# A change to a kernel

A Trainium2 kernel in raw Bass. Each change is traced through the code before it is run; then its result is given, and at the end why.

## The inputs

From the reference program:

~~~python
D_MODEL = 1024
BATCH = 1
SEQ = 512
DEPTH = 2
N_MIXERS = 2
S5_GROUP = 16
S5_GROUPS = D_MODEL // S5_GROUP
S5_STATE = 64
N_HEADS = 16
HEAD_DIM = D_MODEL // N_HEADS
IDX_HEADS = 8
IDX_DIM = 64
TOPK_MAX = 256
Q_BLOCK = 128
ROPE_THETA = 10000.0
D_FF = ((8 * D_MODEL // 3 + 255) // 256) * 256
N_S5 = (DEPTH + 1) // 2
N_DSA = DEPTH // 2
DSA_PROJ = 3 * D_MODEL + IDX_HEADS * IDX_DIM + IDX_DIM + IDX_HEADS
EPS = 1e-6
DEPTH_2 = 1
HEAD_DIM_2 = 64
MEM_LEN = 256
NORM_EPS = 1e-6
NEG = -1e30
SCALE = HEAD_DIM_2 ** -0.5
A_HEADS = 4
A_CONFIGS = ((128, 1), (512, 4), (2048, 16))
B_HEADS = 4
SB_BLOCK = 128
C_HEADS = 4
C_KV_HEADS = 2
C_WINDOW = 128
D_HEADS = 4
MOBA_BLOCK = 256
MOBA_TOPK = 3
MOBA_QCHUNK = 16
BAND_BLOCK = 128
REL_BUCKETS = 32
REL_MAX_DIST = 2048
A_BIAS_LO = 0
C_BIAS_LO = A_HEADS
D_BIAS_LO = A_HEADS + C_HEADS
REL_HEADS = A_HEADS + C_HEADS + D_HEADS
X_HEADS = 4
X_HEAD_DIM = 64
X_W = X_HEADS * X_HEAD_DIM
X_SCALE = X_HEAD_DIM ** -0.5
def setup_inputs(seed=0):
    out = dict(first_inputs(seed))
    for name, value in second_inputs(seed + 1).items():
        if name != "x":
            out[name + "_2"] = value
    return out
def setup_inputs(seed=0):
    import zlib
    import numpy as np
    out = dict(_drawn_inputs(seed))
    spreads = {}
    factors = {'s5_lambda_re': 8.0,
     'dsa_q_norm': 8.0,
     'dsa_k_norm': 8.0,
     'g_mix_2': 3.471,
     'g_group_2': 4.552,
     'sinks_2': 8.0,
     'g_cross_2': 8.0,
     'g_mem_2': 8.0,
     'g_mlp_2': 4.118,
     'g_final_2': 2.745}
    for name, (base, spread) in spreads.items():
        noise = np.random.default_rng([zlib.crc32(name.encode()), seed]).standard_normal(out[name].shape)
        drawn = base * np.exp(spread * noise) if base else spread * noise
        out[name] = jnp.asarray(drawn.astype(out[name].dtype))
    for name, factor in factors.items():
        out[name] = (out[name] * factor).astype(out[name].dtype)
    return out
~~~

## The kernel

This version passes the check below. Parts that the changes do not touch are left out, as marked.

~~~python
from collections import namedtuple
from contextlib import ExitStack
import numpy as np
import concourse.bass as bass
from concourse import mybir
F32 = mybir.dt.float32
F32R = mybir.dt.float32r
I32 = mybir.dt.int32
ALU = mybir.AluOpType
ACT = mybir.ActivationFunctionType
AX = mybir.AxisListType
P = 128
S = 512
# ... lines 14 to 46 left out
Part = namedtuple("Part", "pairs widths ends first last")
def packed(packs):
    units = []
    for p, blocks in enumerate(packs):
        off = 0
        for block in blocks:
            units += [Unit(*u, p, half, off) for half, u in enumerate(block)]
            off += block[0][1].shape[1]
    of = [[t for t, u in enumerate(units) if u.pack == p] for p in range(len(packs))]
    tiles = range(1 + max(u.tile for u in units))
    return units, Part(of, [sum(units[t].k.shape[1] for t in ts if units[t].half == 0) for ts in of], [ts[-1] + 1 for ts in of],
                       [min(u.pack for u in units if u.tile == g) for g in tiles], [max(u.pack for u in units if u.tile == g) for g in tiles])
# ... lines 59 to 66 left out
def shape_constants():
    f = np.float32
    row, col = np.arange(P)[:, None], np.arange(P)[None, :]
    masks = np.stack([np.where(col <= row, 0, -NEG), col >= row, col < row], 1).astype(f)
# ... lines 71 to 115 left out
X_SOFT = 6 * KT
X_XQ = X_SOFT + 6
# ... lines 118 to 154 left out
def program(nc, w, out):
    with ExitStack() as ctx:
        def sem(name):
            return ctx.enter_context(nc.semaphore(name))
# ... lines 159 to 161 left out
        xT_hi = fixed("xT_hi", [P, KT, S], F32R)
# ... lines 163 to 201 left out
        region_at = {n: nc.lookup_mloc(t).addr for n, t in (
            ("arena", arena), ("spare", spare), ("x_hi", xT_hi), ("x_lo", xT_lo), ("w_hi", w_hi), ("w_lo", w_lo), ("raw", raw),
# ... lines 204 to 303 left out
        squares = [place(f"squares{n}", where, at * KB, [P, S]) for n, (where, at) in enumerate((
# ... lines 305 to 334 left out
        turned, x_hi_done, x_lo_done = sem("turned"), sem("x_hi_done"), sem("x_lo_done")
# ... lines 336 to 342 left out
        s5_pw, s5_pw_is, s5_ang, s5_sin = sem("s5_pw"), sem("s5_pw_is"), sem("s5_ang"), sem("s5_sin")
        s5_outa, s5_inw, s5_dec, s5_skip = sem("s5_outa"), sem("s5_inw"), sem("s5_dec"), sem("s5_skip")
        s5_turns, s5_cos, s5_cross, s5_grow, ld_dt, ld_kvv = (
            sem("s5_turns"), sem("s5_cos"), sem("s5_cross"), sem("s5_grow"), sem("ld_dt"), sem("ld_kvv"))
        s5_tab = [sem(f"s5_tab{n}") for n in range(TABS)]
        s5_lag, s5_lag_sb, s5_zero = sem("s5_lag"), sem("s5_lag_sb"), sem("s5_zero")
        s5_taps = [sem("s5_taps0"), sem("s5_taps1")]
        s5_int, s5_int_sb, s5_v, s5_rot, s5_w, s5_cz, s5_x, s5_x_sb, s5_y, s5_gelu = (
            sem("s5_int"), sem("s5_int_sb"), sem("s5_v"), sem("s5_rot"), sem("s5_w"), sem("s5_cz"), sem("s5_x"), sem("s5_x_sb"),
            sem("s5_y"), sem("s5_gelu"))
        x_final = sem("x_final")
        ld_qk, qk_tables = sem("ld_qk"), sem("qk_tables")
        head_sq_done, head_sin, head_added, head_rstd, head_done, q_rstd, key_scaled = (
            sem("head_sq_done"), sem("head_sin"), sem("head_added"), sem("head_rstd"), sem("head_done"), sem("q_rstd"), sem("key_scaled"))
        head_t, head_t_sb, key_cos = sem("head_t"), sem("head_t_sb"), sem("key_cos")
        ki_squared, key_sum = sem("ki_squared"), sem("key_sum")
        ki_sq, ki_rs, ki_done, ki_t, ki_t_sb = sem("ki_sq"), sem("ki_rs"), sem("ki_done"), sem("ki_t"), sem("ki_t_sb")
# ... lines 360 to 366 stand in the diff
        ld_bias, bias_row, bias_row_sb, bias_out, ld_bias_t = (
            sem("ld_bias"), sem("bias_row"), sem("bias_row_sb"), sem("bias_out"), sem("ld_bias_t"))
        grp_sum, grp_row, grp_sq, grp_rstd = sem("grp_sum"), sem("grp_row"), sem("grp_sq"), sem("grp_rstd")
        ld_mem, mem_sq, mem_rstd, ld_last = sem("ld_mem"), sem("mem_sq"), sem("mem_rstd"), sem("ld_last")
        mem_scale, mem_t, mem_t_sb, ld_kvw, kv_done, kv_sb, kv_out, ld_kv = (
            sem("mem_scale"), sem("mem_t"), sem("mem_t_sb"), sem("ld_kvw"), sem("kv_done"), sem("kv_sb"), sem("kv_out"), sem("ld_kv"))
        xq_sb = sem("xq_sb")
        block = ctx.enter_context(nc.Block())
        def f32(ap):
            return ap.bitcast(F32)
        def dsa_block(hp, b):
            mask = masks[:, 0, :] if b == 0 else chosen[:, BLK[b]:BLK[b] + P * (b + 1)]
            return [(qT[:, hp, P * b:P * b + P], kT[:, hp, 0:P * (b + 1)], mask, [v_dsa[:, k, HD * h:HD * h + HD] for k in range(b + 1)],
                     q_ss[:, b, h:h + 1], P * b, None, hp) for h in (2 * hp, 2 * hp + 1)]
        dsa_units, DSA_PART = packed(pack_order([[dsa_block(hp, b) for b in range(TB)] for hp in range(NH // 2)], True))
        def dsa_columns(x, g):
            return x[:, g, :], PS[:, 6 + g % 2, :]
        HYBRID = {"a": (0, 2, 0, v_ab, 0), "b": (4, 6, None, v_ab, 256), "c": (8, 10, 4, v_cd, 0), "d": (12, 14, 8, v_cd, 128)}
        def hybrid_block(group, hp, b):
            q_at, k_at, rel, v, v_at = HYBRID[group]
            first = max(0, b - 1) if group == "c" else 0
            block = []
            for i in range(2):
                h = KV_ORDER[2 * hp + i] if group == "c" else 2 * hp + i
                k_tile = 0 if group == "c" else hp
                v_cols = v_at + HD * (i if group == "c" else h)
                block.append((hqk[:, q_at + hp, P * b:P * b + P], hqk[:, k_at + k_tile, P * first:P * (b + 1)],
                              None if rel is None else bias[:, rel + h, 0:P * (b + 1 - first)][:, ::-1],
                              [v[:, k, v_cols:v_cols + HD] for k in range(first, b + 1)], -1.0, P * b, h if group == "c" else None,
                              2 * "acdb".index(group) + hp))
            return block
        def hybrid_blocks(group):
            return [[hybrid_block(group, hp, b) for b in range(TB)] for hp in range(2)]
        soft_units, SOFT_PART = packed(pack_order(hybrid_blocks("a")) + [[x[b], x[b + 2]] for x in hybrid_blocks("c") for b in range(2)]
# ... lines 401 to 406 stand in the diff
            return gains[:, 8 * KT + k:8 * KT + k + 1]
        def mem_block(hp, b):
            return [(qxT[:, hp, P * b:P * b + P], kxT[:, hp, :], None, [vx[:, m, HD * h:HD * h + HD] for m in range(2)], None, P * b, None, hp)
                    for h in (2 * hp, 2 * hp + 1)]
        mem_units, MEM_PART = packed([[mem_block(hp, b), mem_block(hp, b + 1)] for hp in range(2) for b in (0, 2)])
        def mem_columns(x, g):
            return x[:, g, :], PS[:, 6 + g, :]
        DSA_UNIT, SOFT_UNIT, MEM_UNIT = 0, 64, 112
        PARTS = {DSA_UNIT: DSA_PART, SOFT_UNIT: SOFT_PART, MEM_UNIT: MEM_PART}
        PACK_AT = {DSA_UNIT: 0, SOFT_UNIT: len(DSA_PART.pairs), MEM_UNIT: len(DSA_PART.pairs) + len(SOFT_PART.pairs)}
        def dots_of(u0, u):
            bank = 2 * ((u.pack + (u0 == MEM_UNIT)) % 2) + u.half
            return PS[:, bank, u.off:u.off + u.k.shape[1]]
        def probs_of(u, ring):
            return probs[:, (2 * u.pack + u.half) % ring, u.off:u.off + u.k.shape[1]]
        def turns_until(j0):
            return j0 - (KT if j0 > 3 * KT else 0) - (6 if j0 > X_SOFT else 0) - (2 if j0 > X_MEM else 0)
        HOUT_STEPS = [(j, s, tb, i) for j in range(2) for s in range(2) for i in range(2) for tb in range(TB)]
# ... lines 425 to 432 left out
        def head_slot(name):
            return DSA_SLOT + 3 + 2 * HEADS.index(name)
        def head_panel(name):
            return DSA_PANEL + 2 + HEADS.index(name)
# ... lines 437 to 439 left out
        def _(sp):
# ... lines 441 to 478 left out
            for j in range(4):
                for k in range(0, KT, 4):
# ... lines 481 to 483 left out
                    if g == 0:
# ... lines 485 to 491 left out
                        for b in range(NB):
# ... lines 493 to 497 left out
                            elif b >= 2:
# ... lines 499 to 614 left out
        def _(pool):
            steps = [0]
            def link(ins):
                ins.then_inc(p_step, 1)
                steps[0] += 1
                pool.wait_ge(p_step, steps[0])
# ... lines 621 to 649 left out
            def split_run(g0, n):
                for g in range(g0, g0 + n):
                    if g < SLOTS:
# ... lines 653 to 657 left out
                        pool.tensor_tensor(w_lo[:, g % 2, cols], raw[:, r % 2, cols], f32(w_hi[:, g % 2, cols]), ALU.subtract).then_inc(w_split, 1)
            def dn_split(cc, i):
                for half in range(DN_HALF):
                    hi, lo = dn_w(cc, i, half)
                    pool.wait_ge(dn_hi, 14 * cc + 2 * i + half + 1)
                    pool.tensor_tensor(lo, dn_raw_of(cc, dn_part(cc, half), *DN_QUARTER[dn_order(cc)[i]]), f32(hi),
                                       ALU.subtract).then_inc(dn_lo_pool, 1)
# ... lines 665 to 744 left out
            for name in HEADS[:5]:
                g, panel = head_slot(name), head_panel(name)
                if name == "v0":
                    query_rstd(0)
                    query_rstd(1)
                split_run(g + 2, 1)
                for tb in range(TB):
                    if tb == 2 and name != "k1":
                        split_run(g + 3, 1)
                    if name[0] == "q":
                        head_add(TB * (1 + int(name[1])) + tb)
                    if name[0] == "k":
                        n = TB * int(name[1]) + tb
                        if name == "k0":
                            head_add(3 * TB + n)
                        key_rstd(n, panel, tb)
                    if name == "v0" and tb >= 2:
                        query_rstd(tb)
# ... lines 763 to 770 stand in the diff
                            c = slice(e % STATS - 1, e % STATS + 1)
                            pool.wait_ge(col_prob, u0 + e + 1)
                            link(pool.tensor_tensor(row_sum[:, c], row_sum[:, c], sink_e[:, c], ALU.add))
                            pool.tensor_tensor(inv_sum[:, c], row_sum[:, c], minus_one[:, 0:1].broadcast_to([P, 2]), ALU.pow).then_inc(col_inv, 2)
                        continue
                    pool.wait_ge(col_prob, u0 + e + 1)
                    pool.tensor_tensor(inv_sum[:, c], row_sum[:, c], minus_one[:, 0:1], ALU.pow).then_inc(col_inv, 1)
            split_run(WO_SLOT, 1)
            invert_columns(dsa_units, DSA_UNIT)
            split_run(WO_SLOT + 1, 3)
            norm_rstd(2)
            split_run(WO_SLOT + 5, 1)
            ffn_split(1)
            split_run(HIN_SLOT + 2, HOUT_SLOT - HIN_SLOT - 1)
            invert_columns(soft_units, SOFT_UNIT)
            split_run(HOUT_SLOT + 1, 1)
            pool.wait_ge(grp_sq, 1)
            rsqrt(rstd[:, 16:32], ssq[:, 16:32], 16, 1.0 / 256).then_inc(grp_rstd, 1)
# ... lines 789 to 798 left out
        def _(act):
# ... lines 800 to 806 left out
            def link(ins):
                ins.then_inc(a_step, 1)
                steps[0] += 1
                act.wait_ge(a_step, steps[0])
# ... lines 811 to 925 left out
            def turn_hi(j0, n, gain=None, width=S, dst=xT_hi, view=None, banks=4, k0=0, order=range(KT), at=0):
                for n_th in range(k0, n):
                    k = order[n_th]
                    act.wait_ge(turned, turns_until(j0) + n_th + 1)
                    o, i = dst[:, k, 0:width], PS[:, (k + at) % banks, 0:width]
                    if view:
                        o, i = view(dst, k), turned_rows_of(PS, k)
                    act.activation(o, i, ACT.Copy, scale=1.0 if gain is None else gains[:, gain * KT + k:gain * KT + k + 1]).then_inc(x_hi_done, 1)
# ... lines 934 to 957 left out
            def half_hi(j0, gain, banks, i):
                act.wait_ge(turned, turns_until(j0) + i + 1)
                for q in range(2):
                    k, half = 2 * (i % 4) + q, slice(256 * (i // 4), 256 * (i // 4) + 256)
                    ins = act.activation(xT_hi[:, k, half], PS[:, banks[i], 256 * q:256 * q + 256], ACT.Copy,
                                         scale=gains[:, gain * KT + k:gain * KT + k + 1])
                ins.then_inc(x_hi_done, 1)
# ... lines 965 to 978 left out
            turn_hi(0, 2, view=chunk_view)
            gelu(NB - 2)
            states_out(NB - 1)
            turn_hi(0, 4, view=chunk_view, k0=2)
            gelu(NB - 1)
            turn_hi(0, 6, view=chunk_view, k0=4)
            round_run(1, 1)
            turn_hi(0, KT, view=chunk_view, k0=6)
# ... lines 987 to 1048 left out
            def last_odd(cc, h):
                hi, e = hs_of(cc)[0][:, DN_PAIRS[cc] - 1, :, :], DN_TAILS.index(cc)
# ... lines 1051 to 1065 left out
            def ffn_act(layer):
                g0, t0, c0 = FFN_SLOT[layer], FFN_TILE[layer], FFN_CHUNK[layer]
                last = c0 + FFN_DN - 1
                for j in range(FT):
# ... lines 1070 to 1084 left out
                    elif j % 2:
# ... lines 1086 to 1123 left out
            def head_square(name, tb):
                n = TB * ("q0", "q1", "k0", "k1").index(name) + tb
# ... lines 1126 to 1209 left out
            def sink_exponents(units, u0, pack):
                ts = PARTS[u0].pairs[pack]
                act.wait_ge(col_max, u0 + ts[-1] + 1)
                for t in ts[0:2]:
                    c = slice(t % STATS, t % STATS + 3, 2)
                    act.activation(sink_e[:, c], neg_max[:, c], ACT.Exp, bias=sinks[:, units[t].sink:units[t].sink + 1])
            def exponent(units, u0, t, ring):
                c = slice(t % STATS, t % STATS + 1)
                p = probs_of(units[t], ring)
                act.wait_ge(col_max, u0 + (PARTS[u0].ends[units[t].pack] if units[t].mask is None else t + 1))
                if units[t].mask is None:
                    act.activation(p, dots_of(u0, units[t]), ACT.Exp, bias=neg_max[:, c], accum_out=row_sum[:, c]).then_inc(col_prob, 1)
                else:
                    act.activation(p, p, ACT.Exp, bias=neg_max[:, c], scale=-1.0, accum_out=row_sum[:, c]).then_inc(col_prob, 1)
            def columns_act(units, u0, columns, ring=8, gained=False, ahead=0):
                part, at = PARTS[u0], PACK_AT[u0]
                n = len(part.pairs)
                def turned_copy(p):
                    cols, s = part.widths[p], 2 * (p % 2)
                    act.wait_ge(col_turn, 2 * (at + p) + 2)
                    if p >= 2:
                        act.wait_ge(col_pv, at + p - 1)
                    act.activation(probs_t[:, s:s + 2, 0:cols], PS[:, 4:6, 0:cols], ACT.Copy).then_inc(col_turn_sb, 1)
# ... lines 1233 to 1239 stand in the diff
                        act.activation(o, i, ACT.Copy).then_inc(x_hi_done, 1)
                for p in range(n + 4):
                    if p >= n and p - 4 in part.last:
                        columns_hi(part.last.index(p - 4))
                    if 0 <= p - 2 < n:
                        turned_copy(p - 2)
                    if ahead <= p < n:
                        if units[part.pairs[p][0]].sink is not None:
                            sink_exponents(units, u0, p)
                        for t in part.pairs[p]:
                            exponent(units, u0, t, ring)
                    if p < n and p - 4 in part.last:
                        columns_hi(part.last.index(p - 4))
            values_out("v1", 0, 2)
            exponent(dsa_units, DSA_UNIT, 0, 8)
            exponent(dsa_units, DSA_UNIT, 1, 8)
            values_out("v1", 2, 3)
# ... lines 1257 to 1305 left out
            def stick_after(h):
# ... lines 1307 to 1311 left out
                elif 0 <= (h - 3) // 2 < NB:
# ... lines 1313 to 1330 left out
            for name, (h, _) in WOVEN.items():
# ... lines 1332 to 1337 left out
                elif name == "ck":
# ... lines 1339 to 1358 left out
            for t in range(4):
                exponent(soft_units, SOFT_UNIT, t, 6)
            panel_out(VCD_PANEL, VCD_SLOT + 1, v_cd, 384)
            columns_act(soft_units, SOFT_UNIT, soft_columns, 6, True, 1)
# ... lines 1363 to 1424 left out
        def _(dve):
            steps = [0]
            def link(ins):
                ins.then_inc(v_step, 1)
                steps[0] += 1
                dve.wait_ge(v_step, steps[0])
            def pt(i):
                return small[:, i, :]
            tt, ts, stt = dve.tensor_tensor, dve.tensor_scalar, dve.scalar_tensor_tensor
# ... lines 1434 to 1437 left out
            def exp_small(dst, x, a, b, c):
                link(ts(a, x, 88.0, -87.0, ALU.min, ALU.max))
                link(ts(b.bitcast(I32), a, 1.4426950408889634, None, ALU.mult))
                link(dve.tensor_copy(c, b.bitcast(I32)))
                link(stt(a, c, -0.693359375, a, ALU.mult, ALU.add))
                link(stt(a, c, 2.12194440e-4, a, ALU.mult, ALU.add))
                link(ts(b.bitcast(I32), c, 127.0, 8388608.0, ALU.add, ALU.mult))
                link(ts(c, a, 1.0 / 5040, None, ALU.mult))
                for f in (720, 120, 24, 6, 2, 1):
                    link(stt(c, c, 1.0 / f, a, ALU.add, ALU.mult))
                link(stt(dst, c, 1.0, b, ALU.add, ALU.mult))
# ... lines 1449 to 1455 left out
            link(ts(pt(5).bitcast(I32), pt(9), 0.15915494309189535, None, ALU.mult))
            link(dve.tensor_copy(pt(6), pt(5).bitcast(I32)))
            link(stt(pt(9), pt(6), -6.28125, pt(9), ALU.mult, ALU.add))
            link(stt(pt(9), pt(6), -1.9353071795864769e-3, pt(9), ALU.mult, ALU.add))
            ts(pt(11), pt(9), 3.1415925, -3.1415925, ALU.min, ALU.max).then_inc(s5_ang, 1)
            cycles = CH / (2 * np.pi)
            dve.wait_ge(s5_ang, 1)
            link(ts(pt(10), pt(11), cycles, None, ALU.mult))
            ts(pt(0).bitcast(I32), pt(11), cycles, None, ALU.mult)
            dve.wait_ge(s5_sin, 2)
            link(tt(pt(14), pt(13), pt(13), ALU.mult))
            link(ts(pt(14), pt(14), -2.0, 1.0, ALU.mult, ALU.add))
# ... lines 1468 to 1471 left out
            link(ts(pt(5), pw_r[:, :, 1], -1.0, None, ALU.add))
# ... lines 1473 to 1478 left out
            link(tt(pt(16), pt(16), pt(17), ALU.subtract))
            link(tt(pt(16), pt(16), pt(4), ALU.mult))
            link(ts(pt(15), pt(15), sign[:, 0:1], None, ALU.mult))
# ... lines 1482 to 1486 left out
            link(tt(b_n[:, :, :], bar[:, 0, :, :], bar[:, 1, :, :], ALU.subtract))
# ... lines 1488 to 1491 left out
            def powers(lo, n, e):
# ... lines 1493 to 1495 left out
                link(tt(pw_r[:, :, lo + e:lo + e + n], p[:, 0, :, :], p[:, 1, :, :], ALU.subtract))
# ... lines 1497 to 1501 left out
            for side in range(2):
                rows, gs = slice(GP * side, GP * side + GP), slice(G // 2 * side, G // 2 * side + G // 2)
                link(stt(small[rows, 13, 0:G // 2], small[rows, 0, gs].bitcast(I32), -1.0, small[rows, 10, gs], ALU.mult, ALU.add))
            def chunk_turns():
# ... lines 1506 to 1508 left out
                link(ts(turns_i[:, :, :], turns[:, :, :], 1.0, None, ALU.mult))
                tt(turns[:, :, :], turns[:, :, :], turns_i[:, :, :], ALU.subtract).then_inc(s5_turns, 1)
# ... lines 1511 to 1568 left out
                tt(sz[:, :, 1:NC], z[:, :, 0:NC - 1], tab_s[:, gs, 0:NC - 1], ALU.mult).then_inc(s5_cz, 1)
            dve.wait_ge(s5_pw, 1)
            chunk_turns()
            input_map(0)
            dve.wait_ge(ld_c, 16 * 2)
            output_map(0)
            input_map(1)
            dve.wait_ge(kv_done, 2)
            link(dve.memset(sz[:, :, 0:1], 0.0))
            for b in range(NB):
                rotate_in(b)
                if b == 0:
                    output_map(1)
                if b + 2 < NB:
                    input_map(b + 2)
                scan_chunks(b)
                if b + 2 < NB:
                    output_map(b + 2)
            def turn_lo(j0, n, gain=None, width=S, hi=xT_hi, lo=xT_lo, view=None, banks=4, order=range(KT), at=0):
                for n_th in range(n):
                    k = order[n_th]
                    dve.wait_ge(x_hi_done, j0 + n_th + (2 - n_th % 2 if view else 1))
                    o, h, i = lo[:, k, 0:width], f32(hi[:, k, 0:width]), PS[:, (k + at) % banks, 0:width]
                    if view:
                        o, h, i = view(lo, k), f32(view(hi, k)), turned_rows_of(PS, k)
                        tt(o, i, h, ALU.subtract).then_inc(x_lo_done, 1)
                    else:
                        s = 1.0 if gain is None else gains[:, gain * KT + k:gain * KT + k + 1]
                        stt(o, i, s, h, ALU.mult, ALU.subtract).then_inc(x_lo_done, 1)
            dve.wait_ge(kv_out, 16)
            dve.wait_ge(s5_y, NB - 1)
            turn_lo(0, KT, view=chunk_view)
            def norm_row(n, tb):
                dve.wait_ge(row_rstd, TB * n + tb + 1)
                if n == 6:
                    dve.wait_ge(ld_last, 16)
                    stt(x_out[:, tb, :], x_res[:, tb, :], rstd[:, tb:tb + 1], g_last[:, :], ALU.mult, ALU.mult).then_inc(x_final, 1)
                    return
                ts(x_n[:, tb, 0:512], x_res[:, tb, 0:512], rstd[:, tb:tb + 1], None, ALU.mult).then_inc(norm_left, 1)
            def norm_after(n, tb):
                if tb >= 1:
                    norm_row(n, tb - 1)
                if tb == TB - 1:
                    norm_row(n, tb)
            def half_lo(j0, gain, banks, i):
                dve.wait_ge(x_hi_done, j0 + i + 1)
                for q in range(2):
                    k, half = 2 * (i % 4) + q, slice(256 * (i // 4), 256 * (i // 4) + 256)
                    ins = stt(xT_lo[:, k, half], PS[:, banks[i], 256 * q:256 * q + 256], gains[:, gain * KT + k:gain * KT + k + 1],
                              f32(xT_hi[:, k, half]), ALU.mult, ALU.subtract)
                ins.then_inc(x_lo_done, 1)
            def first_split(g):
                r = raw_of(g)
                dve.wait_ge(w_rounded, r + 1)
                dve.wait_ge(w_split, r)
                tt(w_lo[:, g % 2, :], raw[:, r % 2, :], f32(w_hi[:, g % 2, :]), ALU.subtract).then_inc(w_split, 1)
            def norm_halves(n, add, j0, gain, banks):
                first_split(FIRST_SLOTS[n])
                add(0)
                add(1)
                norm_row(n, 0)
                add(2)
                norm_row(n, 1)
                norm_row(n, 2)
                half_lo(j0, gain, banks, 0)
                add(3)
# ... lines 1635 to 1663 left out
            def pair_sums(cc, m, h):
# ... lines 1665 to 1669 left out
                tt(h_sum[:, 2, :], h[:, 0, 0:256], h[:, 0, 256:512], ALU.subtract)
                dve.wait_ge(v_step, steps[0])
                link(tt(h_sum[:, 1, :], h_sum[:, 0, :], h[:, 0, 0:256], ALU.subtract))
                tt(h_sum[:, 3, :], h[:, 1, 0:256], h_sum[:, 1, :], ALU.subtract).then_inc(hs_sum, 1)
            def pair_rest(cc, m, h):
                (hi, lo), kk = hs_of(cc), pair_of(cc, m)
                dve.wait_ge(hs_rounded, 2 * kk + 1)
                tt(lo[:, m, 0:2, :], h[:, :, 0:256], f32(hi[:, m, 0:2, :]), ALU.subtract)
                tt(lo[:, m, 2, :], h[:, 1, 256:512], f32(hi[:, m, 2, :]), ALU.subtract)
                dve.wait_ge(hs_rounded, 2 * kk + 2)
                dve.wait_ge(hs_sum, kk + 1)
                tt(lo[:, m, 3:DN, :], h_sum[:, :, :], f32(hi[:, m, 3:DN, :]), ALU.subtract).then_inc(hs_done, 1)
            def dn_first_sum(cc):
# ... lines 1683 to 1687 left out
                tt(sum_a[:, ms, :], dn_raw_of(cc, ms, 0, 1), dn_raw_of(cc, ms, 0, 0), ALU.subtract).then_inc(dn_sum, 1)
            def dn_rest_half(cc, i, half):
# ... lines 1690 to 1692 left out
                tt(lo, dn_sum_of(cc, DN_SUM[p])[:, ms, :], f32(hi), ALU.subtract).then_inc(dn_lo_dve, 1)
# ... lines 1694 to 1711 left out
            def dn_dve(cc):
                dve.wait_ge(dn_sum, 4 * cc + 1)
                dve.wait_ge(hs_done, pair_of(cc, DN_WHOLE[cc]))
                tt(sum_b[:, :, :], dn_raw[:, :, 1, 1, :], sum_a[:, :, :], ALU.subtract).then_inc(dn_sum, 1)
# ... lines 1716 to 1719 left out
                tt(sum_a[:, :, :], dn_raw[:, :, 1, 1, :], dn_raw[:, :, 0, 1, :], ALU.subtract).then_inc(dn_sum, 1)
                dn_add(cc, 1)
                dve.wait_ge(dn_lo_dve, 8 * cc + 4)
                tt(sum_b[:, :, :], dn_raw[:, :, 1, 0, :], sum_b[:, :, :], ALU.subtract).then_inc(dn_sum, 1)
# ... lines 1724 to 1731 left out
            def tail_raw(cc, i):
                dve.wait_ge(dn_lo_pool, 6 * cc + 2 * dn_raws(cc).index(i))
                for half in range(DN_HALF):
                    hi, lo = dn_w(cc, i, half)
                    dve.wait_ge(dn_hi, 14 * cc + 2 * i + half + 1)
                    tt(lo, dn_raw_of(cc, dn_part(cc, half), *DN_QUARTER[dn_order(cc)[i]]), f32(hi), ALU.subtract).then_inc(dn_lo_pool, 1)
            def tail_sum(cc, n):
                ms = slice(0, DN_PAIRS[cc])
                o = dn_sum_of(cc, n)[:, ms, :]
                if n == 1:
                    dve.wait_ge(dn_sum, 4 * cc + 1)
                    ins = tt(o, dn_raw_of(cc, ms, 1, 1), sum_a[:, ms, :], ALU.subtract)
                elif n == 2:
                    ins = tt(o, dn_raw_of(cc, ms, 1, 1), dn_raw_of(cc, ms, 0, 1), ALU.subtract)
                else:
                    dve.wait_ge(dn_sum, 4 * cc + 2)
                    dve.wait_ge(dn_lo_dve, 8 * cc + 2)
                    ins = tt(o, dn_raw_of(cc, ms, 1, 0), dn_sum_of(cc, 1)[:, ms, :], ALU.subtract)
                ins.then_inc(dn_sum, 1)
            def last_even(cc, h):
                m, (hi, lo) = DN_PAIRS[cc] - 1, hs_of(cc)
                dve.wait_ge(hs_last_hi, 4 * DN_TAILS.index(cc) + 1)
                tt(lo[:, m, 0, :], h[:, 0, 0:256], f32(hi[:, m, 0, :]), ALU.subtract).then_inc(hs_last_lo, 1)
            def last_odd(cc, h):
                e, m, (hi, lo) = DN_TAILS.index(cc), DN_PAIRS[cc] - 1, hs_of(cc)
                dve.wait_ge(hs_rounded, 2 * pair_of(cc, m))
                link(tt(h_sum[:, 0, :], h[:, 0, 256:512], h[:, 1, 256:512], ALU.add))
                tt(h_sum[:, 1, :], h_sum[:, 0, :], h[:, 0, 0:256], ALU.subtract).then_inc(hs_last_sum, 1)
# ... lines 1760 to 1762 left out
                tt(lo[:, m, 3:5, :], h_sum[:, 0:2, :], f32(hi[:, m, 3:5, :]), ALU.subtract).then_inc(hs_last_lo, 1)
                dn_rest_half(cc, 1, 1)
                tt(h_sum[:, 2, :], h[:, 0, 0:256], h[:, 0, 256:512], ALU.subtract)
                tt(h_sum[:, 3, :], h[:, 1, 0:256], h_sum[:, 1, :], ALU.subtract).then_inc(hs_last_sum, 1)
# ... lines 1767 to 1770 left out
                tt(lo[:, m, 5:DN, :], h_sum[:, 2:4, :], f32(hi[:, m, 5:DN, :]), ALU.subtract)
                tt(lo[:, m, 1:3, :], h[:, 1, :].rearrange("p (c n) -> p c n", n=256), f32(hi[:, m, 1:3, :]),
                   ALU.subtract).then_inc(hs_last_lo, 1)
# ... lines 1774 to 1784 left out
            def ffn_dve(layer):
                g0, t0, c0 = FFN_SLOT[layer], FFN_TILE[layer], FFN_CHUNK[layer]
                last = c0 + FFN_DN - 1
                for j in range(FT):
# ... lines 1789 to 1803 left out
                    elif j % 2:
# ... lines 1805 to 1829 left out
            for j, (dst, scale) in enumerate(((rope_q, -HD ** -0.5), (rope_k, 1.0))):
# ... lines 1831 to 1836 left out
                if scale != 1.0:
                    link(ts(dst[:, :, :, :], dst[:, :, :, :], scale, None, ALU.mult))
            ts(sinks_neg[:, :], sinks[:, :], -1.0, None, ALU.mult).then_inc(qk_tables, 1)
# ... lines 1840 to 1871 left out
            def head(name, tb):
                n = TB * ("q0", "q1", "k0", "k1").index(name) + tb
# ... lines 1874 to 1889 left out
            ts(w_idx[:, :, :], ki_raw[:, :, HD:HD + NI], NI ** -0.5, None, ALU.mult)
# ... lines 1891 to 1899 left out
            def index_score(e):
# ... lines 1901 to 1904 left out
                if h == 0:
                    if e:
                        dve.wait_ge(idx_sum, e)
                    ts(sc[:, 0:n - P], PS[:, e % 4, 0:n - P], w_idx[:, b, h:h + 1], None, ALU.mult)
                    stt(sc[:, n - P:n], PS[:, e % 4, n - P:n], w_idx[:, b, h:h + 1], masks[:, 0, :], ALU.mult, ALU.subtract).then_inc(idx_sum, 1)
                else:
                    dve.wait_ge(idx_sum, e)
                    stt(sc, PS[:, e % 4, 0:n], w_idx[:, b, h:h + 1], sc, ALU.mult, ALU.add).then_inc(idx_sum, 1)
# ... lines 1913 to 1920 left out
            def choose(b):
# ... lines 1922 to 1929 left out
                link(ts(rk, sc, least, BIG, ALU.is_le, ALU.mult))
                link(dve.tensor_reduce(above[:, :], rk, AX.X, ALU.add, negate=True))
                link(ts(eq[:, 0:n], sc, least, BIG, ALU.is_equal, ALU.mult))
                link(dve.tensor_tensor_scan(sn[:, 0:n], one[:, 0:1].broadcast_to([P, n]), eq[:, 0:n], above[:, 0:1], ALU.mult, ALU.add))
                link(stt(sn[:, 0:n], sn[:, 0:n], (TOPK - n) * BIG, eq[:, 0:n], ALU.is_le, ALU.mult))
                tt(chosen[:, cols], rk, sn[:, 0:n], ALU.subtract).then_inc(idx_chosen, 1)
            def columns_row_max(units, u0, t, ring=8):
                u = units[t]
                mask, scale, sink = u.mask, u.scale, u.sink
                p, s, m = probs_of(u, ring), dots_of(u0, u), neg_max[:, t % STATS:t % STATS + 1]
                dve.wait_ge(col_dot, u0 + PARTS[u0].ends[u.pack] - 1 + u.half)
                if 2 * u.pack >= ring:
                    dve.wait_ge(col_turn, 2 * (PACK_AT[u0] + u.pack) + u.half - ring + 1)
                if mask is None:
                    dve.tensor_reduce(m, s, AX.X, ALU.max, negate=True).then_inc(col_max, 1)
                else:
                    if u0 == DSA_UNIT:
                        dve.wait_ge(q_rstd, TB)
                    dve.tensor_tensor_reduce(p, s, mask, scale, -3 * NEG if sink is None else sinks_neg[:, sink:sink + 1],
                                             ALU.add, ALU.min, m).then_inc(col_max, 1)
            def columns_dve(units, u0, j0, columns, first=0, ring=8, gained=False, during=None):
                part = PARTS[u0]
                n = len(part.pairs)
                def normalise(t):
                    p = probs_of(units[t], ring)
                    dve.wait_ge(col_inv, u0 + t + 1)
# ... lines 1956 to 1962 stand in the diff
                        tt(o, i, h, ALU.subtract).then_inc(x_lo_done, 1)
                for p in range(first):
                    for t in part.pairs[p]:
                        normalise(t)
                for p in range(n + 5):
                    if first <= p < n:
                        for t in part.pairs[p]:
                            columns_row_max(units, u0, t, ring)
                    if first <= p - 1 < n:
                        for t in part.pairs[p - 1]:
                            normalise(t)
                    if p - 5 in part.last:
                        columns_lo(part.last.index(p - 5))
                    if during is not None:
                        during(p)
            for i in range(4):
                index_score(i)
            for tb in range(TB):
# ... lines 1981 to 2025 left out
            def stick_rows(p):
# ... lines 2027 to 2033 left out
                tt(squares[k][:, :], o, o, ALU.mult).then_inc(stick_sq, 1)
                link(ts(xT_hi[:, k, :], o, group_gain(k), None, ALU.mult))
                stt(xT_lo[:, k, :], o, group_gain(k), f32(xT_hi[:, k, :]), ALU.mult, ALU.subtract).then_inc(stick_x, 1)
            dve.wait_ge(ld_bias_t, 16)
            columns_dve(soft_units, SOFT_UNIT, X_SOFT, soft_columns, 0, 6, True, stick_rows)
            dve.wait_ge(grp_rstd, 1)
            for c, (j, s, tb, i) in enumerate(HOUT_STEPS):
# ... lines 2041 to 2043 left out
                else:
                    dve.wait_ge(ho_ready, 7 * slot + TB * i + tb + 1)
                if c >= TB:
                    dve.wait_ge(ho_free, hout_freed(c - TB))
                xs, r = x_res[:, tb, 512 * j:512 * j + 512], 16 + 4 * tb + HOUT_GROUPS[s][i]
                ins = stt(xs, PS[:, HOUT_BANKS[c % 8], :], rstd[:, r:r + 1], xs, ALU.mult, ALU.add)
# ... lines 2050 to 2053 left out
                else:
                    ins.then_inc(ho_free, 1)
# ... lines 2056 to 2069 left out
            for j in range(MLP_UP):
                h = mlp_hid[j % 2]
                c, at = divmod(j, MLP_RUN)
                if j == MLP_UP - 1:
# ... lines 2074 to 2083 left out
                    break
# ... lines 2085 to 2090 left out
                elif at == MLP_RUN - 1:
# ... lines 2092 to 2110 left out
            ts(x_out[:, 3, 0:512], x_out[:, 3, 0:512], rstd[:, 3:4], None, ALU.mult).then_inc(x_final, 1)
        @block.tensor
        def _(pe):
# ... lines 2114 to 2235 left out
            def s5_turn(i):
                pe.wait_ge(s5_gelu, i + 5)
                if i >= 2:
                    pe.wait_ge(x_lo_done, 2 * i - 2)
# ... lines 2240 to 2278 left out
            def n_slot(g, par, ni, ks, hi, lo, first, last, n=512, tbs=TB, inc=1, turns=None, after=None, past=0):
                pe.wait_ge(w_split, raw_of(g) + 1)
                for tb in range(tbs):
                    if turns is not None:
                        pe.wait_ge(x_lo_done, turns[tb])
# ... lines 2284 to 2292 left out
                    elif last:
# ... lines 2294 to 2296 left out
            def t_slot(g, par, ti, pair, hi, lo, width=S, step=(2 * P, P), turns=None, after=None):
# ... lines 2298 to 2313 left out
                if after is not None:
                    for k in range(KT):
                        pe.wait_ge(x_lo_done, turns - KT + k + 1)
# ... lines 2317 to 2321 left out
                for k in range(KT):
                    pe.wait_ge(x_lo_done, turns - KT + k + 1)
# ... lines 2324 to 2328 left out
            def half_turn(n, tb, banks, j0, freed=None):
# ... lines 2330 to 2333 left out
                for i in range(4):
                    if tb == 2 and banks[4 + i] in banks[0:4]:
                        pe.wait_ge(x_lo_done, j0 + banks.index(banks[4 + i]) + 1)
# ... lines 2337 to 2353 left out
            def t_slot_halves(g, par, ti, n, j0, freed):
# ... lines 2355 to 2357 left out
                def tile(t, k, half):
                    cols, width = slice(256 * k + P * t, 256 * k + P * t + P), slice(256 * half, 256 * half + 256)
                    return three(PS[:, t, width], w_hi[:, par, cols], w_lo[:, par, cols],
                                 xT_hi[:, k, width], xT_lo[:, k, width], True, k == 0, k == KT - 1)
                for k in range(KT):
                    if k % 2 == 0:
                        pe.wait_ge(x_lo_done, j0 + k // 2 + 1)
# ... lines 2365 to 2370 left out
                for k in range(KT):
                    if k % 2 == 0:
                        pe.wait_ge(x_lo_done, j0 + 5 + k // 2)
# ... lines 2374 to 2378 left out
            def n_slot_first(g, par, ni, n, j0):
                banks = 2 * PANEL_BANKS
                pe.wait_ge(w_split, raw_of(g) + 1)
                def rows(i, tb):
                    pe.wait_ge(x_lo_done, j0 + 4 * (tb // 2) + i + 1)
                    if i == 0:
                        pe.wait_ge(n_free, ni * TB + tb + 1)
                    for k in (2 * i, 2 * i + 1):
                        cols = slice(512 * k, 512 * k + 512)
                        ins = three(PS[:, 4 + tb, :], w_hi[:, par, cols], w_lo[:, par, cols],
                                    xT_hi[:, k, P * tb:P * tb + P], xT_lo[:, k, P * tb:P * tb + P], False, k == 0, False)
# ... lines 2390 to 2401 left out
            for j in range(4):
                for k in range(2 if j < 3 else 1):
                    g = GLU_SLOT + 2 * j + k
                    n_slot(g, g % 2, GLU_PANEL + j, range(4 * k, 4 * k + 4), xT_hi, xT_lo, k == 0, k == 1,
                           turns=None if j else [4 * k + 4] * TB, after=None if g else last_turn)
            g = GLU_SLOT + 7
            n_slot_halves(g, g % 2, GLU_PANEL + 3, range(4, KT), xT_hi, xT_lo, 0, FIRST_BANKS + LATE_BANKS, KT)
# ... lines 2409 to 2440 left out
            def dn_lo_ready(cc, i, half):
                p = dn_order(cc)[i]
                if p in DN_QUARTER:
                    pe.wait_ge(dn_lo_pool, 6 * cc + 2 * dn_raws(cc).index(i) + half + 1)
                else:
                    pe.wait_ge(dn_lo_dve, 8 * cc + 2 * DN_SUM[p] + half + 1)
            def dn_bank_free(cc, i, t):
                p = dn_order(cc)[i]
                if p in DN_BEHIND:
                    pe.wait_ge(dn_added, 14 * cc + 2 * dn_order(cc).index(DN_BEHIND[p]) + t + 1)
            def dn_pe(cc, tiles_free, panels, products=DN):
# ... lines 2452 to 2455 left out
                for i in range(products):
                    if dn_order(cc)[i] == 2:
                        pe.wait_ge(t_free, tiles_free)
                    if cc in DN_TAILS and i < 4:
                        pe.wait_ge(hs_last_lo, 3 * DN_TAILS.index(cc) + (1, 2, 2, 3)[i])
# ... lines 2461 to 2477 left out
            def ffn_pe(layer, n, j0, freed, panels):
                g0, t0 = FFN_SLOT[layer], FFN_TILE[layer]
                t_slot_halves(g0, g0 % 2, t0, n, j0, freed)
                for j in range(1, FT):
# ... lines 2482 to 2485 left out
                    t_slot(g, g % 2, t0 + j, (t0 + j) % 2, xT_hi, xT_lo)
# ... lines 2487 to 2494 left out
            def panel(g0, ni, n=512, after=None, past=0):
                for k in range(2):
                    n_slot(g0 + k, (g0 + k) % 2, ni, range(4 * k, 4 * k + 4), xT_hi, xT_lo, k == 0, k == 1, n, after=after, past=past)
# ... lines 2498 to 2514 left out
            n_slot(g + 1, (g + 1) % 2, DSA_PANEL, range(4, KT), xT_hi, xT_lo, False, True, turns=[3 * KT] * TB)
            pe.wait_ge(w_split, raw_of(g + 2) + 1)
            for k in range(KT):
# ... lines 2518 to 2520 left out
                ins = three(PS[0:HD + NI, 3, :], w_hi[:, g % 2, cols], w_lo[:, g % 2, cols], xT_hi[:, k, :], xT_lo[:, k, :],
# ... lines 2522 to 2569 left out
            def columns_dot(units, u0, s_read, t):
                u = units[t]
                rows = slice(HD * u.half, HD * u.half + HD)
                if u.pack >= 2:
                    pe.wait_ge(s_read, u0 + PARTS[u0].ends[u.pack - 2])
                mm(dots_of(u0, u), u.q[rows], u.k[rows], start=True, stop=True).then_inc(col_dot, 1)
            def columns_pe(units, u0, j0, s_read, banks=None, ring=8, ahead=0):
                part, at = PARTS[u0], PACK_AT[u0]
                n = len(part.pairs)
                def turn(p):
                    for half in range(2):
                        for t in part.pairs[p][half::2]:
                            u = units[t]
                            pe.wait_ge(col_norm, u0 + t + 1)
# ... lines 2584 to 2587 left out
                def weigh(p):
                    pe.wait_ge(col_turn_sb, at + p + 1)
                    for g in (g for g in range(2, len(part.first)) if part.first[g] == p):
                        pe.wait_ge(x_lo_done, j0 + g - 1)
                    for t in part.pairs[p][0::2]:
                        u = units[t]
                        for j in range(len(u.v)):
                            for i in range(2):
                                ins = mm(PS[HD * i:HD * i + HD, 6 + u.tile % 2, u.at:u.at + P], units[t + i].v[j],
                                         probs_t[:, 2 * (p % 2) + i, u.off + P * j:u.off + P * j + P], start=j == 0, stop=j == len(u.v) - 1)
                    ins.then_inc(col_pv, 1)
                for p in range(n + 3):
                    if ahead <= p < n:
                        for t in part.pairs[p]:
                            columns_dot(units, u0, s_read, t)
# ... lines 2603 to 2620 left out
            n_slot(g, g % 2, WO_PANEL, range(4), xT_hi, xT_lo, True, False, turns=[last - 4, last - 4, last - 1, last])
            n_slot(g + 1, (g + 1) % 2, WO_PANEL, range(4, KT), xT_hi, xT_lo, False, True, turns=[last] * TB)
            g = WO_SLOT + 2
            n_slot(g, g % 2, WO_PANEL + 1, range(4), xT_hi, xT_lo, True, False)
            n_slot_halves(g + 1, (g + 1) % 2, WO_PANEL + 1, range(4, KT), xT_hi, xT_lo, 2, FIRST_BANKS + LATE_BANKS, 4 * KT)
            ffn_pe(1, 2, 4 * KT, (n_free, TB * (WO_PANEL + 3)), WO_PANEL + 2)
            def hin_tile(name, after=None):
                g, ti, _, _ = HIN_TILES[name]
                t_slot(g, g % 2, ti, ti % 2, xT_hi, xT_lo, after=after)
            def hin_single(name, after):
# ... lines 2631 to 2633 left out
                for k in range(KT):
                    cols = slice(P * k, P * k + P)
                    ins = three(PS[:, 2 * (ti % 2), :], w_hi[:, g % 2, cols], w_lo[:, g % 2, cols], xT_hi[:, k, :], xT_lo[:, k, :],
# ... lines 2637 to 2689 left out
            def soft_ahead(place):
                if place == 2:
                    pe.wait_ge(st_out, 2)
                if place in (4, 5):
                    if place == 4:
                        pe.wait_ge(t_free, HIN_TILE + 10)
                    for t in (2 * place - 8, 2 * place - 7):
                        columns_dot(soft_units, SOFT_UNIT, col_max, t)
            panel(VCD_SLOT, VCD_PANEL, 384, after=soft_ahead)
            columns_pe(soft_units, SOFT_UNIT, X_SOFT, col_max, TB * (VCD_PANEL + 2), 6, 1)
            def group_sums():
                pe.wait_ge(soft_sq, 6)
                pe.wait_ge(stick_sq, 2)
                for hp in range(2):
                    for group in range(4):
                        ins = mm(PS[32 * group:32 * group + 32, 5, :], ones[:, 0:32], squares[2 * group + hp][:, :],
# ... lines 2706 to 2712 left out
            for c, (j, s, tb, i) in enumerate(HOUT_STEPS):
# ... lines 2714 to 2717 left out
                if c == 0:
                    pe.wait_ge(x_lo_done, X_SOFT + 4)
                if 5 <= c < 7:
                    pe.wait_ge(x_lo_done, X_SOFT + c)
                if c == 7:
                    pe.wait_ge(grp_sq, 1)
                if (j, s, i, tb) == (0, 1, 0, 0):
                    pe.wait_ge(stick_x, 2)
                if c >= 8:
# ... lines 2727 to 2729 left out
                    else:
                        pe.wait_ge(ho_free, hout_freed(c - 8))
                for hp in range(2):
                    k, cols = 2 * HOUT_GROUPS[s][i] + hp, slice(512 * (2 * i + hp), 512 * (2 * i + hp) + 512)
                    ins = three(PS[:, bank, :], w_hi[:, par, cols], w_lo[:, par, cols], xT_hi[:, k, P * tb:P * tb + P],
                                xT_lo[:, k, P * tb:P * tb + P], False, hp == 0, hp == 1)
                ins.then_inc(w_used if tb == TB - 1 and i == 1 else ho_ready, 1)
# ... lines 2737 to 2747 left out
            t_slot(XQ_SLOT, XQ_SLOT % 2, XQ_TILE, 0, xT_hi, xT_lo, turns=X_XQ + KT, after=mem_ahead)
# ... lines 2749 to 2752 left out
            def xo_part(j, tb, k):
                if k == 0:
                    pe.wait_ge(n_free, TB * (XO_PANEL + j) + tb + 1)
                pe.wait_ge(x_lo_done, X_MEM + 1 + (k if tb < 3 else 1))
                cols = slice(D * k + 512 * j, D * k + 512 * j + 512)
                ins = three(PS[:, 4 + tb, :], w_hi[:, par, cols], w_lo[:, par, cols],
                            xT_hi[:, k, P * tb:P * tb + P], xT_lo[:, k, P * tb:P * tb + P], False, k == 0, k == 1)
# ... lines 2760 to 2768 left out
            for j in range(MLP_UP):
# ... lines 2770 to 2773 left out
                t_slot(g, g % 2, ti, j % 2, xT_hi, xT_lo, turns=None if j else X_MLP + KT)
# ... lines 2775 to 2819 left out
~~~

## The check

Each version is built for the chip and then run in the instruction-level simulator with its race detector on. The run must end, and the outputs must be finite and agree with the reference within bounds. A version can fail by a data race, a semaphore race, a deadlock, NaN or inf, wrong values, a read of memory that it has not written, or a refusal by the build. The simulator fills memory that was never written with NaN and refuses most reads of bytes that still belong to an earlier tile.

## Change 1, to the kernel above

~~~diff
--- before.py
+++ after.py
@@ -360,7 +360,7 @@
         idx_dot, idx_relu, idx_sum, idx_chosen = sem("idx_dot"), sem("idx_relu"), sem("idx_sum"), sem("idx_chosen")
         st_dot, st_sig, st_prob, st_turn, st_turn_sb, st_pv, st_out = (
             sem("st_dot"), sem("st_sig"), sem("st_prob"), sem("st_turn"), sem("st_turn_sb"), sem("st_pv"), sem("st_out"))
-        stick_x, stick_sq, soft_sq, ho_ready, ho_free = sem("stick_x"), sem("stick_sq"), sem("soft_sq"), sem("ho_ready"), sem("ho_free")
+        stick_x, stick_sq, soft_sq, soft_o, ho_ready, ho_free = sem("stick_x"), sem("stick_sq"), sem("soft_sq"), sem("soft_o"), sem("ho_ready"), sem("ho_free")
         col_dot, col_max, col_prob, col_inv, col_norm, col_turn, col_turn_sb, col_pv = (
             sem("col_dot"), sem("col_max"), sem("col_prob"), sem("col_inv"), sem("col_norm"), sem("col_turn"), sem("col_turn_sb"),
             sem("col_pv"))
@@ -401,6 +401,7 @@
                                        + pack_order(hybrid_blocks("d"), True))
         stick_units = [u for x in hybrid_blocks("b") for b in (0, 2, 1, 3) for u in x[b]]
         SOFT_TILES, STICK_TILES = [0, 1, 4, 5, 6, 7], [2, 3]
+        SOFT_COPIED = 4
         def soft_columns(x, g):
             return x[:, SOFT_TILES[g], :], PS[:, 6 + g % 2, :]
         def group_gain(k):
@@ -763,8 +764,15 @@
                 if name == "k1":
                     pool.wait_ge(key_scaled, 2)
                     split_run(g + 3, 1)
+            def soft_square(g):
+                row = squares[SOFT_TILES[g]][:, :]
+                pool.wait_ge(x_lo_done, X_SOFT + g + 1)
+                pool.tensor_tensor(row, row, row, ALU.mult).then_inc(soft_sq, 1)
             def invert_columns(units, u0):
+                part = PARTS[u0]
                 for e in range(len(units)):
+                    if u0 == SOFT_UNIT and e in part.ends and part.ends.index(e) - 5 in part.last[:SOFT_COPIED]:
+                        soft_square(part.last.index(part.ends.index(e) - 5))
                     c = slice(e % STATS, e % STATS + 1)
                     if units[e].sink is not None:
                         if e % 2:
@@ -1233,7 +1241,9 @@
                 def columns_hi(g):
                     o, i = columns(xT_hi, g)
                     act.wait_ge(col_pv, at + part.last[g] + 1)
-                    if gained:
+                    if gained and g < SOFT_COPIED:
+                        act.activation(squares[SOFT_TILES[g]][:, :], i, ACT.Copy).then_inc(soft_o, 1)
+                    elif gained:
                         act.activation(squares[SOFT_TILES[g]][:, :], i, ACT.Square).then_inc(soft_sq, 1)
                         act.activation(o, i, ACT.Copy, scale=group_gain(SOFT_TILES[g])).then_inc(x_hi_done, 1)
                     else:
@@ -1956,7 +1966,13 @@
                     ts(p, p, inv_sum[:, t % STATS:t % STATS + 1], None, ALU.mult).then_inc(col_norm, 1)
                 def columns_lo(g):
                     (o, i), (h, i) = columns(xT_lo, g), columns(f32(xT_hi), g)
-                    dve.wait_ge(x_hi_done, j0 + g + 1)
+                    if gained and g < SOFT_COPIED:
+                        row = squares[SOFT_TILES[g]][:, :]
+                        dve.wait_ge(soft_o, g + 1)
+                        link(ts(columns(xT_hi, g)[0], row, group_gain(SOFT_TILES[g]), None, ALU.mult))
+                        stt(o, row, group_gain(SOFT_TILES[g]), h, ALU.mult, ALU.subtract).then_inc(x_lo_done, 1)
+                        return
+                    dve.wait_ge(x_hi_done, j0 + g + 1 - (SOFT_COPIED if gained else 0))
                     if gained:
                         stt(o, i, group_gain(SOFT_TILES[g]), h, ALU.mult, ALU.subtract).then_inc(x_lo_done, 1)
                     else:
~~~

### Trace

1. The diff, hunk by hunk.
 - Semaphore list: adds `soft_o`.
 - Constants: adds `SOFT_COPIED = 4`.
 - Pool: adds `soft_square(g)`, which waits on `x_lo_done`, squares `squares[SOFT_TILES[g]]` in place and increments `soft_sq`. `invert_columns` calls it at some pack boundaries.
 - ACT `columns_hi`: for gained tiles g = 0..3, one Copy of PSUM bank 6 + g%2 into `squares[...]` with `soft_o` replaces Square (`soft_sq`) plus scaled Copy into `xT_hi` (`x_hi_done`).
 - DVE `columns_lo`: for g = 0..3 it waits on `soft_o`, writes `xT_hi`, then writes `xT_lo` with `x_lo_done`. For g = 4, 5 its wait on `x_hi_done` drops by 4.

2. Data path of a copied tile, g = 0 (tile 0, bank 6). ACT: `act.wait_ge(col_pv, at + part.last[g] + 1)`, then Copy to `squares[0]`, `soft_o` = 1. DVE: `dve.wait_ge(soft_o, g + 1)` waits for 1, reads the row, multiplies by the gain into `xT_hi[:, 0, :]`. Is the rounded value complete before `stt` reads it as `h`? The `ts` is wrapped in `link`, which increments `v_step` and waits for it. The Trainium skill says that a same-engine read-after-write on the Vector engine needs a semaphore; this one has it. The old form took the product from PSUM, the new one from an fp32 copy of the same values, so hi and lo agree. All operands are SBUF.

3. Does the writer change of `xT_hi` from ACT to DVE lose an order against PE's earlier projection reads? ACT reaches its copy only after `col_pv`, which follows those matmuls in PE's program order, and the Trainium skill states that matmuls complete in that order. DVE follows through `soft_o`, so the overwrite is behind the same point.

4. Is bank 6 or 7 freed too early? PE's `weigh` waits `x_lo_done, j0 + g - 1` before the first block of tile g. For g = 2 that is X_SOFT + 1, tile 0's lo, which follows tile 0's `soft_o`, hence ACT's PSUM read. DVE no longer reads those banks for g < 4. Tiles 4 and 5 reuse banks 6 and 7 behind tiles 2 and 3, the same way. Closed.

5. Pool's in-place square. `pool.wait_ge(x_lo_done, X_SOFT + g + 1)` comes after both DVE reads of the row: the `stt` itself increments, and the `ts` was linked before it. PE reads the rows after `pe.wait_ge(soft_sq, 6)`, with two increments from ACT and four from Pool; six out of six are required, so no mixture passes early. Pool touches SBUF only, which it may.

6. Does Pool call `soft_square` four times? The call stands at e equal to an entry of `part.ends`, with `part.ends.index(e) - 5` equal to a last pack. For tile g it fires at e = `ends[last[g] + 5]`. Since e runs to 47, the pack `last[g] + 5` must not be the final one, whose end is 48. `columns_lo` also runs at p = last + 5, but its loop goes to n + 4. The c group has four packs, and tile 3 ends with its fourth; the d group then follows. Four d packs leave no such boundary, five make `last[3] + 5` the final pack (end 48, never visited), six make it the pack before. `pack_order` is in the left-out lines, so this stays open. If the call is missed, `soft_sq` ends at 5 and PE stops in `group_sums`.

7. Can Pool and DVE wait on each other? At that call Pool has finished inverses through pack last + 5. DVE reaches `columns_lo(g)` at p = last + 5, needing the inverses of pack last + 4 only. Row maxima for that pack precede it. Pool's wait is therefore met.

8. The running count of `x_hi_done`. The constants read `X_SOFT = 6 * KT` and `X_XQ = X_SOFT + 6`, with KT = 8: 48 and 54. In the earlier version ACT's six scaled Copies raised the count 48 to 54. Was 48 exact on entry? The old wait `j0 + g + 1` had to be reachable and also guard each tile's `xT_hi`, so yes. Now only tiles 4 and 5 increment: 49, 50. The lowered wait for them is 48 + 4 + 1 - 4 = 49 and 48 + 5 + 1 - 4 = 50: right inside this stage.

9. Who makes up the missing four? `stick_rows` increments `stick_sq` and uses `link`; no `x_hi_done`. The new DVE `ts` into `xT_hi` increments `v_step`. No hunk changes `X_XQ`, `turn_lo`, `half_lo` or a later j0. So the count leaves the soft stage at 50, four below `X_XQ`.

10. The next stage. PE's `t_slot(XQ_SLOT, ..., turns=X_XQ + KT, ...)` waits `x_lo_done` up to 54 + 8 = 62. `x_lo_done` itself is still right at 54, because DVE incremented it six times. The eight next lo increments come behind a wait in the printed helpers: `half_lo` has `dve.wait_ge(x_hi_done, j0 + i + 1)` and `turn_lo` has the same form. The call at X_XQ lies in left-out lines, but both helpers carry the absolute j0.
 - First trip, i = 0: waits for 55. ACT's first gives 51; its fifth gives 55. This may already stop if the fifth turn needs a bank that DVE must free.
 - Middle, i = 3: waits for 58, met by ACT's eighth, 50 + 8 = 58.
 - i = 4: waits for 59. ACT's eight are spent.
 - Last, i = 7: waits for 62, four more than exist.

11. Could ACT move on to its next x_hi increments, those of the memory attention at `X_MEM`? `columns_hi` waits for `col_pv`, which needs PE's dots of the query projection, which PE makes only after `x_lo_done` reaches 62. DVE is stuck at 58 or below in lo increments. The circle PE, ACT, DVE closes.

12. Weighing. The data accesses of the soft stage are ordered by `soft_o`, the `link`, `x_lo_done` and `soft_sq`; raised waits only delay DVE, so the shortfall opens no race. The certain fault on every schedule is the four missing `x_hi_done` increments; the boundary count of step 6 may stop PE even earlier, with the same kind of failure. The forecast is a run that stalls with DVE waiting on `x_hi_done`.

Verdict before the run: it deadlocks (chance of passing: 4 in 100).

### Result

The version deadlocked.

~~~text
DeadlockException: Deadlock detected!
simulate(): machine quiescent with 13 timeline(s) still parked — deadlock:
  Core 0: PE is stuck at I-15178 (EventSemaphore, just before kernel.py:2721): soft_sq (Sem222) is 5 and must be >= 6. Everything found on this core that adds to it has run; ACT I-3438 (Activation, kernel.py:1247) is the last in program order.
  Core 0: DVE is stuck at I-6683 (EventSemaphore, just before kernel.py:2065): grp_rstd (Sem242) is 0 and must be >= 1. PL I-1388 (TensorTensor, kernel.py:637) would add 1, but comes 1 instruction after I-1386, where PL is stuck.
  Core 0: SP is stuck at I-588 (DMACopy, kernel.py:461): w_split (Sem103) is 85 and must be >= 86. PL I-1390 (TensorTensor, kernel.py:659)
~~~

## Trying a fix

Step 6: PE's `soft_sq` stands at 5 of 6, so Pool missed `soft_square(3)`; it must follow the loop. Steps 9 to 11 find the hidden second fault: four `x_hi_done` increments. ACT's Copies can supply them in tile order, replacing `soft_o`.

~~~diff
--- before.py
+++ after.py
@@ -361,5 +361,5 @@
         st_dot, st_sig, st_prob, st_turn, st_turn_sb, st_pv, st_out = (
             sem("st_dot"), sem("st_sig"), sem("st_prob"), sem("st_turn"), sem("st_turn_sb"), sem("st_pv"), sem("st_out"))
-        stick_x, stick_sq, soft_sq, soft_o, ho_ready, ho_free = sem("stick_x"), sem("stick_sq"), sem("soft_sq"), sem("soft_o"), sem("ho_ready"), sem("ho_free")
+        stick_x, stick_sq, soft_sq, ho_ready, ho_free = sem("stick_x"), sem("stick_sq"), sem("soft_sq"), sem("ho_ready"), sem("ho_free")
         col_dot, col_max, col_prob, col_inv, col_norm, col_turn, col_turn_sb, col_pv = (
             sem("col_dot"), sem("col_max"), sem("col_prob"), sem("col_inv"), sem("col_norm"), sem("col_turn"), sem("col_turn_sb"),
@@ -792,4 +792,5 @@
             split_run(HIN_SLOT + 2, HOUT_SLOT - HIN_SLOT - 1)
             invert_columns(soft_units, SOFT_UNIT)
+            soft_square(SOFT_COPIED - 1)
             split_run(HOUT_SLOT + 1, 1)
             pool.wait_ge(grp_sq, 1)
@@ -1243,5 +1244,5 @@
                     act.wait_ge(col_pv, at + part.last[g] + 1)
                     if gained and g < SOFT_COPIED:
-                        act.activation(squares[SOFT_TILES[g]][:, :], i, ACT.Copy).then_inc(soft_o, 1)
+                        act.activation(squares[SOFT_TILES[g]][:, :], i, ACT.Copy).then_inc(x_hi_done, 1)
                     elif gained:
                         act.activation(squares[SOFT_TILES[g]][:, :], i, ACT.Square).then_inc(soft_sq, 1)
@@ -1969,9 +1970,9 @@
                     if gained and g < SOFT_COPIED:
                         row = squares[SOFT_TILES[g]][:, :]
-                        dve.wait_ge(soft_o, g + 1)
+                        dve.wait_ge(x_hi_done, j0 + g + 1)
                         link(ts(columns(xT_hi, g)[0], row, group_gain(SOFT_TILES[g]), None, ALU.mult))
                         stt(o, row, group_gain(SOFT_TILES[g]), h, ALU.mult, ALU.subtract).then_inc(x_lo_done, 1)
                         return
-                    dve.wait_ge(x_hi_done, j0 + g + 1 - (SOFT_COPIED if gained else 0))
+                    dve.wait_ge(x_hi_done, j0 + g + 1)
                     if gained:
                         stt(o, i, group_gain(SOFT_TILES[g]), h, ALU.mult, ALU.subtract).then_inc(x_lo_done, 1)
~~~

Pool's fourth square follows the last inverse, which lets DVE reach `columns_lo(3)`, so `soft_sq` reaches 6. ACT alone raises `x_hi_done` from 48 to 54 in tile order, and both DVE waits match it. For the copied tiles the count now means that the row is ready, not `xT_hi`; a left-out reader of that count could race. PE's printed readers wait for `x_lo_done`, so a pass is likely. Chance of passing: 88 in 100.

The patched version passed the check.

The pass bears out that the missing call was that for g = 3: a second square of another tile would have spoilt its values. The patched version was not run on a chip. The patch cures both faults and keeps the new split of work; no run tested the count hunks alone. "it must follow the loop" is too strict: a loop that also visits e = 48, for that call alone, would serve. "lets DVE reach": DVE needs the inverses of pack last + 4 only.

## Why change 1 failed

Two rules from the code decide the case. A semaphore wait needs increments that add up to the value it names, and a call tied to a boundary runs only where the loop's index takes that value. The d group's blocks are 20 times 128 columns wide in each half, and a bank holds 512 columns, so the group has at least five packs; with six or more, all four calls would have run. It therefore has five, the boundary of tile 3 is the end 48, and Pool's `e` stops at 47. A chip would hang too, since no instruction left to run adds the sixth.

The second fault, which the first run never reached, breaks the rule that an absolute wait counts every earlier increment. Before the change, ACT's `columns_hi` served every soft tile in a loop `for p in range(n + 4)` that passes the last pack.

The trace in hindsight. The forecast was right, but its leading cause was not the one met first. Step 6 named the real fault and left it open because `pack_order` is left out; the results settle it.

Step 5: "two increments from ACT and four from Pool" is false of the failing version; Pool made three.

Step 12: "a run that stalls with DVE waiting on `x_hi_done`" is false; DVE waits for `grp_rstd`, and PE for `soft_sq`, before the query projection.

The shortfall of steps 8 to 11 (50 against 54) recounts correctly, but no run showed it; steps 10 and 11 rest partly on left-out calls. The patched version does not have it: ACT's four Copies raise `x_hi_done` again.

To carry over. When increments move to another engine's loop and fire at boundary values of its index, check that the last boundary, here the end 48, is visited by the range. Also recount every later absolute wait on the semaphore that lost increments.
